# Early output projection: a third feature block for row block 4, and later slots for row blocks 4 to 7

A Trainium2 kernel in Tile, reviewed for correctness before it was run.

## The reference

~~~python
import math
import jax
import jax.numpy as jnp
from jax import lax
import numpy as np
D_MODEL = 1024
BATCH = 1
SEQ = 1024
DEPTH = 2
HEAD_DIM = 64
A_HEADS = 4
A_WIDTH = A_HEADS * HEAD_DIM
DILATED_PATTERNS = ((128, 1), (512, 4), (2048, 16))
ALIBI_MAX_EXP = 8.0
B_HEADS = 6
B_Q_RANK = 256
B_KV_RANK = 128
B_NOPE = 64
B_ROPE = 32
B_V = 64
B_QK = B_NOPE + B_ROPE
B_WIDTH = B_HEADS * B_V
C_HEADS = 6
C_KV_HEADS = 2
C_WIDTH = C_HEADS * HEAD_DIM
C_KV_WIDTH = C_KV_HEADS * HEAD_DIM
MIX_WIDTH = A_WIDTH + B_WIDTH + C_WIDTH
GRID_W = 64
ROPE_THETA = 10000.0
Q_BLOCK = 128
NORM_EPS = 1e-6
MASK_VALUE = -1e30
IN_SPLITS = (A_WIDTH, A_WIDTH, A_WIDTH, A_WIDTH,
             B_Q_RANK, B_KV_RANK, B_ROPE, B_WIDTH,
             C_WIDTH, C_KV_WIDTH, C_KV_WIDTH, C_WIDTH)
IN_COLS = sum(IN_SPLITS)
kernel_name = 'hybrid_dilated_mla_axial_gqa_encoder'
def rms_norm(x, g):
    x32 = x.astype(jnp.float32)
    y = x32 * lax.rsqrt(jnp.mean(x32 * x32, axis=-1, keepdims=True) + NORM_EPS)
    return (y * g.astype(jnp.float32)).astype(x.dtype)
def rope(x, pos):
    dr = x.shape[-1]
    half = dr // 2
    freqs = ROPE_THETA ** (-2.0 * jnp.arange(half, dtype=jnp.float32) / dr)
    ang = pos.astype(jnp.float32)[:, None] * freqs[None, :]
    cos = jnp.cos(ang)[:, None, :]
    sin = jnp.sin(ang)[:, None, :]
    x1 = x[..., :half].astype(jnp.float32)
    x2 = x[..., half:].astype(jnp.float32)
    return jnp.concatenate([x1 * cos - x2 * sin, x2 * cos + x1 * sin], axis=-1).astype(x.dtype)
def split_cols(proj):
    parts = []
    off = 0
    for w in IN_SPLITS:
        parts.append(proj[..., off:off + w])
        off += w
    return parts
def dense_attention(q, k, v):
    B, S, Hq, dk = q.shape
    Hkv = k.shape[2]
    G = Hq // Hkv
    dv = v.shape[-1]
    nblk = S // Q_BLOCK
    scale = dk ** -0.5
    qb = q.reshape(B, nblk, Q_BLOCK, Hkv, G, dk).transpose(1, 0, 2, 3, 4, 5)
    def one_block(qblk):
        s = jnp.einsum('bqkgd,bskd->bkgqs', qblk, k, preferred_element_type=jnp.float32) * scale
        p = jax.nn.softmax(s, axis=-1).astype(v.dtype)
        return jnp.einsum('bkgqs,bskd->bqkgd', p, v)
    out = lax.map(one_block, qb)
    return out.transpose(1, 0, 2, 3, 4, 5).reshape(B, S, Hq * dv)
def dilated_attention(q, k, v, slopes):
    B, S, H, hd = q.shape
    scale = hd ** -0.5
    outs = []
    lses = []
    for window, dil in DILATED_PATTERNS:
        half = window // (2 * dil)
        L = S // dil
        nb = -(-L // half)
        pad = nb * half - L
        def by_residue(a):
            return a.reshape(B, L, dil, H, hd)
        qd = jnp.pad(by_residue(q), ((0, 0), (0, pad), (0, 0), (0, 0), (0, 0)))
        qd = qd.reshape(B, nb, half, dil, H, hd)
        kp = jnp.pad(by_residue(k), ((0, 0), (half, pad + half), (0, 0), (0, 0), (0, 0)))
        vp = jnp.pad(by_residue(v), ((0, 0), (half, pad + half), (0, 0), (0, 0), (0, 0)))
        kp = kp.reshape(B, nb + 2, half, dil, H, hd)
        vp = vp.reshape(B, nb + 2, half, dil, H, hd)
        kw = jnp.concatenate([kp[:, :-2], kp[:, 1:-1], kp[:, 2:]], axis=2)
        vw = jnp.concatenate([vp[:, :-2], vp[:, 1:-1], vp[:, 2:]], axis=2)
        s = jnp.einsum('bnidhe,bnjdhe->bndhij', qd, kw, preferred_element_type=jnp.float32) * scale
        qi = jnp.arange(half)
        kj = jnp.arange(3 * half) - half
        delta = kj[None, :] - qi[:, None]
        key_pos = jnp.arange(nb)[:, None] * half + kj[None, :]
        valid = (jnp.abs(delta) <= half)[None] & ((key_pos >= 0) & (key_pos < L))[:, None, :]
        dist = (jnp.abs(delta) * dil).astype(jnp.float32)
        bias = -slopes[:, None, None] * dist[None]
        s = s + bias[None, None, None]
        s = jnp.where(valid[None, :, None, None], s, MASK_VALUE)
        m = jnp.max(s, axis=-1, keepdims=True)
        p = jnp.exp(s - m)
        den = jnp.sum(p, axis=-1, keepdims=True)
        o = jnp.einsum('bndhij,bnjdhe->bnidhe', (p / den).astype(v.dtype), vw)
        lse = (m + jnp.log(den))[..., 0]
        o = o.reshape(B, nb * half, dil, H, hd)[:, :L].reshape(B, S, H, hd)
        lse = lse.transpose(0, 1, 4, 2, 3).reshape(B, nb * half, dil, H)[:, :L].reshape(B, S, H)
        outs.append(o.astype(jnp.float32))
        lses.append(lse)
    w = jax.nn.softmax(jnp.stack(lses, axis=0), axis=0)
    out = jnp.sum(w[..., None] * jnp.stack(outs, axis=0), axis=0)
    return out.astype(q.dtype)
def setup_inputs(seed: int = 0) -> dict:
    key = jax.random.key(seed)
    ks = jax.random.split(key, 16)
    def nrm(k, shape, scale):
        return jax.random.normal(k, shape, jnp.float32) * scale
    def gain(k, shape):
        return 1.0 + 0.02 * jax.random.normal(k, shape, jnp.float32)
    return {
        'x': jax.random.normal(ks[0], (BATCH, SEQ, D_MODEL), jnp.float32),
        'norm_g': gain(ks[1], (DEPTH, D_MODEL)),
        'w_in': nrm(ks[2], (DEPTH, D_MODEL, IN_COLS), D_MODEL ** -0.5),
        'a_q_norm_g': gain(ks[3], (DEPTH, HEAD_DIM)),
        'a_k_norm_g': gain(ks[4], (DEPTH, HEAD_DIM)),
        'b_q_lat_norm_g': gain(ks[5], (DEPTH, B_Q_RANK)),
        'b_kv_lat_norm_g': gain(ks[6], (DEPTH, B_KV_RANK)),
        'w_b_q_up': nrm(ks[7], (DEPTH, B_Q_RANK, B_HEADS * B_QK), B_Q_RANK ** -0.5),
        'w_b_kv_up': nrm(ks[8], (DEPTH, B_KV_RANK, B_HEADS * (B_NOPE + B_V)), B_KV_RANK ** -0.5),
        'b_q_norm_g': gain(ks[9], (DEPTH, B_QK)),
        'b_k_norm_g': gain(ks[10], (DEPTH, B_QK)),
        'c_q_norm_g': gain(ks[11], (DEPTH, HEAD_DIM)),
        'c_k_norm_g': gain(ks[12], (DEPTH, HEAD_DIM)),
        'w_out': nrm(ks[13], (DEPTH, MIX_WIDTH, D_MODEL), MIX_WIDTH ** -0.5),
    }
def reference(x, norm_g, w_in, a_q_norm_g, a_k_norm_g, b_q_lat_norm_g, b_kv_lat_norm_g,
              w_b_q_up, w_b_kv_up, b_q_norm_g, b_k_norm_g, c_q_norm_g, c_k_norm_g, w_out):
    B, S, _ = x.shape
    t = jnp.arange(S)
    n_rows = S // GRID_W
    row = jnp.repeat(jnp.arange(n_rows), GRID_W)
    col = jnp.tile(jnp.arange(GRID_W), n_rows)
    slopes = 2.0 ** (-ALIBI_MAX_EXP * jnp.arange(1, A_HEADS + 1, dtype=jnp.float32) / A_HEADS)
    half_c = HEAD_DIM // 2
    for l in range(DEPTH):
        h = rms_norm(x, norm_g[l])
        proj = h @ w_in[l]
        (aq, ak, av, ag, bq_lat, bkv_lat, bk_pe, bg, cq, ck, cv, cg) = split_cols(proj)
        qa = rms_norm(aq.reshape(B, S, A_HEADS, HEAD_DIM), a_q_norm_g[l])
        ka = rms_norm(ak.reshape(B, S, A_HEADS, HEAD_DIM), a_k_norm_g[l])
        va = av.reshape(B, S, A_HEADS, HEAD_DIM)
        ya = dilated_attention(qa, ka, va, slopes).reshape(B, S, A_WIDTH) * jax.nn.silu(ag)
        qb = (rms_norm(bq_lat, b_q_lat_norm_g[l]) @ w_b_q_up[l]).reshape(B, S, B_HEADS, B_QK)
        kvb = (rms_norm(bkv_lat, b_kv_lat_norm_g[l]) @ w_b_kv_up[l]).reshape(B, S, B_HEADS, B_NOPE + B_V)
        k_nope = kvb[..., :B_NOPE]
        vb = kvb[..., B_NOPE:]
        k_pe = jnp.broadcast_to(bk_pe[:, :, None, :], (B, S, B_HEADS, B_ROPE))
        qb = rms_norm(qb, b_q_norm_g[l])
        kb = rms_norm(jnp.concatenate([k_nope, k_pe], axis=-1), b_k_norm_g[l])
        qb = jnp.concatenate([qb[..., :B_NOPE], rope(qb[..., B_NOPE:], t)], axis=-1)
        kb = jnp.concatenate([kb[..., :B_NOPE], rope(kb[..., B_NOPE:], t)], axis=-1)
        yb = dense_attention(qb, kb, vb) * jax.nn.silu(bg)
        qc = rms_norm(cq.reshape(B, S, C_HEADS, HEAD_DIM), c_q_norm_g[l])
        kc = rms_norm(ck.reshape(B, S, C_KV_HEADS, HEAD_DIM), c_k_norm_g[l])
        vc = cv.reshape(B, S, C_KV_HEADS, HEAD_DIM)
        qc = jnp.concatenate([rope(qc[..., :half_c], row), rope(qc[..., half_c:], col)], axis=-1)
        kc = jnp.concatenate([rope(kc[..., :half_c], row), rope(kc[..., half_c:], col)], axis=-1)
        yc = dense_attention(qc, kc, vc) * jax.nn.silu(cg)
        y = jnp.concatenate([ya, yb, yc], axis=-1)
        x = x + y @ w_out[l]
    return x
_drawn_inputs = setup_inputs
def setup_inputs(seed=0):
    import zlib
    import numpy as np
    out = dict(_drawn_inputs(seed))
    spreads = {}
    factors = {'norm_g': 8.0,
     'a_q_norm_g': 8.0,
     'a_k_norm_g': 8.0,
     'b_q_lat_norm_g': 8.0,
     'b_kv_lat_norm_g': 8.0,
     'b_q_norm_g': 8.0,
     'b_k_norm_g': 8.0,
     'c_q_norm_g': 8.0,
     'c_k_norm_g': 8.0}
    for name, (base, spread) in spreads.items():
        noise = np.random.default_rng([zlib.crc32(name.encode()), seed]).standard_normal(out[name].shape)
        drawn = base * np.exp(spread * noise) if base else spread * noise
        out[name] = jnp.asarray(drawn.astype(out[name].dtype))
    for name, factor in factors.items():
        out[name] = (out[name] * factor).astype(out[name].dtype)
    return out
~~~

## The kernel before

This version passed the check below.

Parts that the change does not touch are left out, as marked.

~~~python
import math
from contextlib import ExitStack
import concourse.bass as bass
import concourse.tile as tile
from concourse import mybir
from concourse._compat import with_exitstack
F32 = mybir.dt.float32
F32R = mybir.dt.float32r
I32 = mybir.dt.int32
AF = mybir.ActivationFunctionType
ALU = mybir.AluOpType
AX = mybir.AxisListType
P = 128
SEQ = 1024
NCH = SEQ // P
DEPTH = 2
EPS = 1e-6
RSQRT_SEED = 0x5F3759DF
BQK = 96
AH, BH, CH = 4, 6, 6
N_U = 28
EARLY = {2: (2, 3), 3: (2, 3), 4: (2, 3), 5: (2, 3, 4), 6: (2, 3, 4), 7: (2, 3, 4)}
def late(m):
    e = EARLY.get(m, ())
    n = e[0] if e else 4
    return tuple(range(n)), tuple(k for k in range(n, 8) if k not in e)
@with_exitstack
def hybrid_encoder(
    ctx: ExitStack,
    tc: tile.TileContext,
    x_t, norm_g, w_lat, w_v, w_a, w_c, w_g, w_q_up, w_kv_up, w_out,
    a_g, lat_g, b_g, c_g,
    ident_in, order_in, cosc_in, sinc_in, cosb_in, sinb_in, bias_in,
    out_t,
):
    nc = tc.nc
    V, G, A, T = nc.vector, nc.gpsimd, nc.scalar, nc.tensor
    cp = ctx.enter_context(tc.tile_pool(name="consts", bufs=1))
    sp = ctx.enter_context(tc.tile_pool(name="work", bufs=1))
    pp = ctx.enter_context(tc.tile_pool(name="psum", bufs=2, space=bass.MemoryType.PSUM))
    dp = ctx.enter_context(tc.tile_pool(name="scratch", bufs=1, space=bass.MemoryType.DRAM))
    ctx.enter_context(tc.manual_schedule(engines={mybir.EngineType.Activation}))
    uid = [0]
    def nm(s):
        uid[0] += 1
        return f"{s}_{uid[0]}"
    def U(dt=F32, shape=(P, SEQ)):
        return sp.tile(list(shape), dt, tag="U", name=nm("u"), bufs=N_U)
    def QB(dt=F32, shape=(P, 1152)):
        return sp.tile(list(shape), dt, tag="QB", name=nm("qb"), bufs=8)
    def H(dt=F32, shape=(P, 512)):
        return sp.tile(list(shape), dt, tag="H", name=nm("h"), bufs=6)
    def WR(dt=F32, shape=(P, 512)):
        return sp.tile(list(shape), dt, tag="Wr", name=nm("wr"), bufs=3)
    def WH(shape=(P, 512)):
        return sp.tile(list(shape), F32R, tag="Wh", name=nm("wh"), bufs=4)
    def WL(shape=(P, 512)):
        return sp.tile(list(shape), F32R, tag="Wl", name=nm("wl"), bufs=4)
    def SM(n, tag="sm", bufs=1, dt=F32):
        return sp.tile([P, n], dt, tag=tag, name=nm(tag), bufs=bufs)
    def PS():
        return pp.tile([P, 1024], F32, tag="S", name=nm("S"), bufs=2)
    def PT():
        return pp.tile([P, 512], F32, tag="T", name=nm("T"), bufs=4)
    def PA():
        return pp.tile([P, 512], F32, tag="T", name=nm("acc"), bufs=4)
    def f32(ap):
        return ap.bitcast(F32)
    ident = cp.tile([P, P], F32, name="ident")
    ones = cp.tile([P, P], F32, name="ones")
    V.memset(ones, 1.0)
    pick3 = cp.tile([P, 3], F32, name="pick3")
    V.memset(pick3, 0.0)
    for i, (a, b) in enumerate(((0, 64), (64, 96), (96, 128))):
        V.memset(pick3[a:b, i:i + 1], 1.0)
    cosc = cp.tile([P, NCH, 64], F32, name="cosc")
    sinc = cp.tile([P, NCH, 64], F32, name="sinc")
    cosb = cp.tile([P, NCH, 32], F32, name="cosb")
    sinb = cp.tile([P, NCH, 32], F32, name="sinb")
    def load_tables():
        nc.sync.dma_start(ident, ident_in)
        nc.sync.dma_start(cosb, cosb_in)
        nc.sync.dma_start(sinb, sinb_in)
        nc.sync.dma_start(cosc, cosc_in)
        nc.sync.dma_start(sinc, sinc_in)
    def rsqrt(x, n, tag):
        y = SM(n, tag + "y", 2)
        a = SM(n, tag + "a", 1)
        yi, xi = y.bitcast(I32), x.bitcast(I32)
        V.tensor_scalar(yi, xi, 1, None, ALU.logical_shift_right)
        V.tensor_scalar(yi, yi, -1, RSQRT_SEED, ALU.mult, ALU.add)
        for _ in range(3):
            V.tensor_tensor(a, y, y, ALU.mult)
            V.scalar_tensor_tensor(a, a, -0.5, x, ALU.mult, ALU.mult)
            V.scalar_tensor_tensor(y, a, 1.5, y, ALU.add, ALU.mult)
        return y
    def head_factors(ss, reps, n, r, r2, tag):
        m = NCH * reps
        t = SM(m, tag + "t", 1)
        if r is None:
            V.tensor_scalar(t, ss, 1.0 / n, EPS, ALU.mult, ALU.add)
            return rsqrt(t, m, tag)
        tv = t.rearrange("p (c h) -> p c h", h=reps)
        V.tensor_tensor(tv, ss.rearrange("p (c h) -> p c h", h=reps),
                        r2.unsqueeze(2).to_broadcast([P, NCH, reps]), ALU.mult)
        V.tensor_scalar(t, t, 1.0 / n, EPS, ALU.mult, ALU.add)
        y = rsqrt(t, m, tag)
        yv = y.rearrange("p (c h) -> p c h", h=reps)
        V.tensor_tensor(yv, yv, r.unsqueeze(2).to_broadcast([P, NCH, reps]), ALU.mult)
        return y
    flip = [0]
    def split(raw, hi, lo, eng=None):
        A.activation(hi, raw, AF.Copy)
        if eng is None:
            flip[0] ^= 1
            eng = V if flip[0] else G
        eng.tensor_tensor(lo, raw, f32(hi), ALU.subtract)
    class Stream:
        def __init__(self):
            self.todo, self.ready = [], []
        def add(self, src, shape, wide=False, eng=None):
            self.todo.append((src, shape, wide, eng))
        def fetch(self, depth):
            while self.todo and self.todo[0] and len(self.ready) < depth:
                src, shape, wide, eng = self.todo.pop(0)
                n = math.prod(shape[1:])
                raw = WR()[:, :n]
                if wide:
                    both = QB(F32R)
                    hi, lo = both[:, :n], both[:, n:2 * n]
                else:
                    hi, lo = WH()[:, :n], WL()[:, :n]
                view = raw
                if len(shape) == 3:
                    view = raw.rearrange("p (k c) -> p k c", c=shape[2])
                nc.sync.dma_start(view, src)
                split(raw, hi, lo, eng)
                self.ready.append((hi, lo))
        def hold(self):
            self.todo.append(None)
        def go_on(self):
            assert self.todo.pop(0) is None
        def next(self, depth=3):
            self.fetch(1)
            piece = self.ready.pop(0)
            self.fetch(depth)
            return piece
    ws = Stream()
    def x_prepare(k, x32, g_sb, xh, xl, parts=(slice(0, SEQ),)):
        hi, lo = U(F32R), U(F32R)
        for s in parts:
            A.activation(hi[:, s], x32[:, s], AF.Copy, scale=g_sb[:, k:k + 1])
            V.scalar_tensor_tensor(lo[:, s], x32[:, s], g_sb[:, k:k + 1], f32(hi[:, s]), ALU.mult, ALU.subtract)
        xh.append(hi)
        xl.append(lo)
    def x_square(k, x32, ss):
        if k == 0:
            A.activation(ss, x32, AF.Square)
        else:
            sq = QB()[:, :SEQ]
            A.activation(sq, x32, AF.Square)
            G.tensor_tensor(ss, ss, sq, ALU.add)
    def banks8():
        t0, t1, a0, a1 = PT(), PT(), PA(), PA()
        s0, s1 = PS(), PS()
        return [t0, t1, a0, a1, s0[:, :512], s0[:, 512:], s1[:, :512], s1[:, 512:]]
    def project(n, xh, xl, before=None, depth=3):
        bk = banks8()
        for k in range(8):
            if before is not None:
                before(k)
            wh, wl = ws.next(depth)
            for c in range(NCH):
                o = bk[c][:, :n]
                s = slice(c * P, (c + 1) * P)
                T.matmul(o, xh[k][:, s], wh, start=(k == 0), stop=False)
                T.matmul(o, xl[k][:, s], wh, start=False, stop=False)
                T.matmul(o, xh[k][:, s], wl, start=False, stop=(k == 7))
        return bk
    x_scr = dp.tile([SEQ, SEQ], F32, name="x_scr")
    def load_gains(l):
        g = {}
        g["x"] = sp.tile([P, 8], F32, tag="gx", name=nm("gx"), bufs=2)
        nc.sync.dma_start(g["x"], norm_g[l])
        return g
    def load_gains2(l, g):
        g["lat"] = sp.tile([P, 3], F32, tag="glat", name=nm("glat"), bufs=1)
        nc.sync.dma_start(g["lat"], lat_g[l])
        ga = g["a2"] = sp.tile([P, 2], F32, tag="ga", name=nm("ga"), bufs=1)
        for half in range(2):
            nc.sync.dma_start(ga[64 * half:64 * half + 64, :], a_g[l].rearrange("t d -> d t"))
        gb = g["b2"] = sp.tile([P, 2], F32, tag="gb", name=nm("gb"), bufs=1)
        V.memset(gb, 1.0)
        nc.sync.dma_start(gb[0:64, :], b_g[l, :, 0:64].rearrange("t d -> d t"))
        gpe = sp.tile([P, 2, 32], F32, tag="gpe", name=nm("gpe"), bufs=1)
        nc.sync.dma_start(gpe, b_g[l, :, 64:96].partition_broadcast(P))
        g["pe"] = gpe
        gc2 = g["c2"] = H()[:, :128].rearrange("p (t d) -> p t d", t=2)
        nc.sync.dma_start(gc2, c_g[l].partition_broadcast(P))
    def make_gains2(g):
        ga, gb, gc2 = g["a2"], g["b2"], g["c2"]
        gaq = sp.tile([P, 1], F32, tag="gaq", name=nm("gaq"), bufs=1)
        V.tensor_scalar(gaq, ga[:, 0:1], 0.125, None, ALU.mult)
        g["aq"], g["ak"] = gaq, ga[:, 1:2]
        gbq = sp.tile([P, 1], F32, tag="gbq", name=nm("gbq"), bufs=1)
        V.tensor_scalar(gbq, gb[:, 0:1], BQK ** -0.5, None, ALU.mult)
        g["bq"], g["bk"] = gbq, gb[:, 1:2]
        gc = sp.tile([P, 8, 64], F32, tag="gc", name=nm("gc"), bufs=1)
        V.tensor_scalar(gc[:, 0:6, :], gc2[:, 0:1, :].to_broadcast([P, 6, 64]), 0.125, None, ALU.mult)
        V.tensor_copy(gc[:, 6:8, :], gc2[:, 1:2, :].to_broadcast([P, 2, 64]))
        g["c"] = gc
    state = {}
    WARM, SK = 12, 3
    MV = 2
    LS, UL = (2, 3, 4), (3, 4, 5)
    stores = []
    def later(f):
# ... lines 218 to 221 left out
    def layer(l, xh, xl, ss, g, bg_x):
        qk_a = dp.tile([2, 4, P, SEQ], F32, name=nm("qk_a"))
        qc_a = dp.tile([2, 2, P, SEQ], F32, name=nm("qc_a"))
        qk_c = dp.tile([2, 4, P, SEQ], F32, name=nm("qk_c"))
        va = dp.tile([SEQ, AH, P], F32, name=nm("va"))
        vw = dp.tile([SEQ, AH, P], F32, name=nm("vw"))
        vc = dp.tile([SEQ, 2, P], F32, name=nm("vc"))
        vb = dp.tile([SEQ, BH, P], F32, name=nm("vb"))
        x_part = dp.tile([SEQ, SEQ], F32, name=nm("x_part"))
        gates = dp.tile([8, P, SEQ], F32, name=nm("gates"))
# ... lines 232 to 319 left out
        NV = 416
# ... lines 321 to 340 left out
        kpe = sp.tile([P, NCH, 32], F32, tag="kpe", name=nm("kpe"), bufs=1)
# ... lines 342 to 581 left out
        QT, KT, VT, TAB = {}, {}, {}, {}
# ... lines 583 to 598 left out
        LO, HI = slice(0, 64), slice(64, 128)
# ... lines 600 to 723 left out
        order = sp.tile([P, 264], F32, tag="gc", name=nm("order"), bufs=1)
# ... lines 725 to 736 left out
        def a_load_tab(h):
            tab = sp.tile([P, 768], F32, tag="tab", name=nm("tab"), bufs=2)
# ... lines 739 to 743 left out
        def a_s(h, m):
            if m == 0:
                Xa[h] = sp.tile([P, 2, 24], F32, tag="st", name=nm("st"), bufs=3)
# ... lines 747 to 824 left out
            Xa[h] = [sc, z]
        def a_x4p(h):
            sc, z = Xa[h]
            ps = PT()
            T.matmul(ps[:, 0:32], perm[:, 1, :], z[:, 0:32], start=True, stop=True)
            Xa[h] = [sc, ps]
        def a_x5(h):
            sc, ps = Xa[h]
            z, s2c = SM(64, "z", 1), SM(8, "s2c", 2)
            V.tensor_tensor(z[:, 0:32].rearrange("p (c b) -> p c b", b=4),
                            ps[:, 0:32].rearrange("p (c b) -> p c b", b=4),
                            pick[:, 0:1, :].to_broadcast([P, 8, 4]), ALU.mult)
            V.tensor_reduce(s2c, z[:, 0:32].rearrange("p (c b) -> p c b", b=4), op=ALU.add, axis=AX.X)
            Xa[h] = [sc, s2c]
        def a_norm_w(h, n):
            pt = Pa[h, n // 2][:, n % 2, :]
            a, b = (64 if n == 0 else 0), (192 if n == 7 else 256)
            G.tensor_scalar(pt[:, a:b], pt[:, a:b], Xa[h][0][:, n:n + 1], 1.0, ALU.mult, ALU.mult)
        def a_norm_c(h, n):
            pt = Pa[h, n // 2][:, n % 2, :]
            G.tensor_scalar(pt[:, 256:512], pt[:, 256:512], Xa[h][1][:, n:n + 1], 1.0, ALU.mult, ALU.mult)
        def a_t(h, i):
            ps = PT()
            def pw(n):
                return Pa[h, n // 2][:, n % 2, :]
            if i < 4:
                for kb in range(2):
                    for s in range(2):
                        o = kb * 256 + s * P
                        T.transpose(ps[:, o:o + P], pw(2 * i + s)[:, 256 + kb * P:256 + (kb + 1) * P], ident)
                PTs["a", h, i] = split_pt(ps)
                return
            blocks = ((1, 2), (3, 4), (5, 6), (7,))[i - 4]
            for x, b in enumerate(blocks):
                T.transpose(ps[:, x * 256:x * 256 + P], pw(b - 1)[:, 128:256], ident)
                T.transpose(ps[:, x * 256 + P:x * 256 + 256], pw(b)[:, 0:128], ident)
            if i < 7:
                PTs["a", h, i] = split_pt(ps)
                return
            T.transpose(ps[0:64, 256:384], pw(0)[:, 64:128], ident)
            T.transpose(ps[0:64, 384:512], pw(7)[:, 128:192], ident)
            ph, pl = WH(), WL()
            parts = ((slice(0, P), slice(0, 256)), (LO, slice(256, 512)))
            for rows, cols in parts:
                A.activation(ph[rows, cols], ps[rows, cols], AF.Copy)
            for rows, cols in parts:
                V.tensor_tensor(pl[rows, cols], ps[rows, cols], f32(ph[rows, cols]), ALU.subtract)
            PTs["a", h, i] = (ph, pl)
        def a_v(h, i):
            ph, pl = PTs.pop(("a", h, i))
            if i < 4:
                if i % 2 == 0:
                    accs["a", h, "c"] = PA()
                o = accs["a", h, "c"][LO, (i % 2) * 256:(i % 2) * 256 + 256]
                for kb in range(2):
                    w = Vcl[h][:, 2 * i + kb, :]
                    s = slice(kb * 256, kb * 256 + 256)
                    T.matmul(o, w[:, LO], ph[:, s], start=(kb == 0), stop=False)
                    T.matmul(o, w[:, LO], pl[:, s], start=False, stop=False)
                    T.matmul(o, w[:, HI], ph[:, s], start=False, stop=(kb == 1))
                if i % 2 == 1:
                    a_end(h, "c", i // 2)
                return
            if i == 4:
                accs["a", h, 0] = PA()
            if i == 5:
                accs["a", h, 1] = PA()
            def mm(half, q0, w, rows, cols, start=False, stop=False):
                o = accs["a", h, half][LO, q0 * P:q0 * P + (cols.stop - cols.start)]
                T.matmul(o, w[rows, LO], ph[rows, cols], start=start, stop=False, skip_group_check=True)
                T.matmul(o, w[rows, LO], pl[rows, cols], start=False, stop=False, skip_group_check=True)
                T.matmul(o, w[rows, HI], ph[rows, cols], start=False, stop=stop, skip_group_check=True)
            full = slice(0, P)
            if i == 4:
                mm(0, 0, Vs[h][:, 1, :], full, slice(0, 256), start=True)
                mm(0, 1, Vs[h][:, 2, :], full, slice(256, 512))
            elif i == 5:
                mm(0, 2, Vs[h][:, 3, :], full, slice(0, 256))
                mm(0, 3, Vs[h][:, 4, :], full, slice(256, 384))
                mm(1, 0, Vs[h][:, 4, :], full, slice(384, 512), start=True)
            elif i == 6:
                mm(1, 0, Vs[h][:, 5, :], full, slice(0, 256))
                mm(1, 1, Vs[h][:, 6, :], full, slice(256, 512))
            else:
                mm(0, 0, Vs[h][:, 0, :], LO, slice(256, 384), stop=True)
                mm(1, 2, Vs[h][:, 7, :], full, slice(0, 256))
                mm(1, 3, Vs[h][:, 8, :], LO, slice(384, 512), stop=True)
                a_end(h, 0, 0)
                a_end(h, 1, 1)
                for n in range(4):
                    Pa.pop((h, n))
        a_parts = {}
        def a_end(h, what, half):
            acc = accs.pop(("a", h, what))
            fc, par = feat(("a", h))
            if fc not in pairs:
                gate_load(fc)
            rows = slice(64 * par, 64 * par + 64)
            y = pairs[fc][0]
            if what == "c":
                A.activation(y[rows, half * 512:half * 512 + 512], acc[LO], AF.Copy)
            else:
                yv = y.rearrange("p (r s i) -> p s r i", r=4, s=2)[rows, half]
                V.tensor_tensor(yv, acc[LO].rearrange("p (i r) -> p r i", r=4), yv, ALU.add)
        Fw, Fx, Fp = {}, {}, {}
        def f_load(m):
            ks = EARLY[m]
            n = len(ks) * P
            raw = WR()[:, :n]
            if 2 * n <= 512:
                both = H(F32R)
                hi, lo = both[:, :n], both[:, n:2 * n]
            else:
                hi, lo = H(F32R)[:, :n], H(F32R)[:, :n]
            nc.sync.dma_start(raw.rearrange("p (k c) -> p k c", c=P), w_out[l, m, :, ks[0]:ks[-1] + 1, :])
            G.tensor_scalar(hi, raw, 1.0, 1.0, ALU.mult, ALU.mult)
            G.tensor_tensor(lo, raw, f32(hi), ALU.subtract)
            Fw[m] = (hi, lo)
            t = Fx[m] = U()
            nc.sync.dma_start(t, (x_t if l == 0 else x_scr)[m * P:(m + 1) * P, :])
        def f_mm(m, half):
            ps = Fp[m, half] = PT()
            hi, lo = Fw[m]
            s = slice(half * 512, half * 512 + 512)
            n = len(EARLY[m])
            for i, k in enumerate(EARLY[m]):
                w = slice(i * P, i * P + P)
                T.matmul(ps, hi[:, w], yh[k][:, s], start=(i == 0), stop=False)
                T.matmul(ps, hi[:, w], yl[k][:, s], start=False, stop=False)
                T.matmul(ps, lo[:, w], yh[k][:, s], start=False, stop=(i == n - 1))
        def f_add(m, half):
            t = Fx[m][:, half * 512:half * 512 + 512]
            V.tensor_tensor(t, Fp.pop((m, half)), t, ALU.add)
            if half:
                nc.sync.dma_start(x_part[m * P:(m + 1) * P, :], Fx.pop(m))
        base_a = 16 * BH
        LAG_D = 12
        AS0, AT0, AD, FB, GS, DV, AV = -15, 4, 4, -1, 4, 2, 2
        FA = (10, 14)
        ADD_DVE = [('c', h) for h in range(CH)]
        HI_POOL = ()
        OW, OF, ON, OP = 23, 15, 2, 4.5
        CHAIN = ((2, 6), (4, 4.5), (5, 0), (5, 1.5), (6, 0), (8, 4.5), (9, 0))
        start = {hd: 16 * i + (8 * AH + AT0 if hd[0] == "c" else 0) for i, hd in enumerate(heads)}
        at_slot = {}
        def put(s, f, pri=5):
            at_slot.setdefault(s, []).append((pri, len(at_slot.get(s, [])), f))
        for i, hd in enumerate(heads):
            for c in range(NCH):
                s = start[hd] + 2 * c - LAG_D
                put(s, lambda hd=hd, c=c: qk(hd, c), 4)
                put(s + 2, lambda hd=hd, c=c: soft(hd, c), 2)
                put(s + 3, lambda hd=hd, c=c: norm(hd, c), 0)
        last_dense = base_a - 2 - LAG_D
        def a_slot(k):
            return base_a + AS0 + AD * k // 2
        for h in range(AH):
            for m in range(4):
                s = a_slot(4 * h + m)
                put(s, lambda h=h, m=m: a_s(h, m), 8)
                put(s + 1, lambda h=h, m=m: a_exp(h, 2 * m), 3)
                put(s + 2, lambda h=h, m=m: a_exp(h, 2 * m + 1), 8)
            s = a_slot(4 * h + 3) + 1
            for (d, pri), f in zip(CHAIN, (a_x1, a_x1p, a_x2, a_x3, a_x4, a_x4p, a_x5)):
                put(s + d, lambda h=h, f=f: f(h), pri)
            t0 = base_a + AT0 + 8 * h
            for n in range(8):
                put(t0 - 2 + n // 2, lambda h=h, n=n: a_norm_c(h, n), 6)
            for i, ns in enumerate(((0, 1, 2), (3, 4), (5, 6), (7,))):
                for n in ns:
                    put(t0 + 2 + i, lambda h=h, n=n: a_norm_w(h, n), 6)
        for i, hd in enumerate(heads):
            for half in range(2):
                for j in range(8):
                    s = start[hd] + 8 * half + j
                    put(s, lambda hd=hd, half=half, j=j: tv_t(hd, half, j), 1)
                    put(s + DV, lambda hd=hd, half=half, j=j: tv_v(hd, half, j), 9)
                s = start[hd] + 8 * half + 8 + DV
                put(s, lambda hd=hd, half=half: tv_end(hd, half), 1)
                fc, par = feat(hd)
                if par:
                    d = FB if hd == ("b", BH - 1) else 0
                    put(s + 2 + d, lambda fc=fc, half=half: fin_gate(fc, half), 6)
                    put(s + 4 + d, lambda fc=fc, half=half: fin_split(fc, half), 6)
        for h in range(AH):
            for i in range(8):
                s = base_a + AT0 + 8 * h + i
                put(s, lambda h=h, i=i: a_t(h, i), 1)
                put(s + AV, lambda h=h, i=i: a_v(h, i), 5)
            if h % 2:
                for half in range(2):
                    put(base_a + AT0 + 8 * h + FA[0] + half, lambda h=h, half=half: fin_gate(h // 2, half), 6)
                    put(base_a + AT0 + 8 * h + FA[1] + half, lambda h=h, half=half: fin_split(h // 2, half), 6)
        F0, FN, FP, FL = -10, 5, 6.5, 8
        for i, m in enumerate(EARLY):
            s = base_a + F0 + FN * i
            put(s - FL, lambda m=m: f_load(m), 9)
            for half in range(2):
                put(s + 2 * half, lambda m=m, half=half: f_mm(m, half), FP)
                put(s + 2 * half + 1, lambda m=m, half=half: f_add(m, half), 6)
        turns = (-23, -22, -19, -17)
        for i, hd in enumerate(heads):
            kind, h = hd
            s = start[hd]
            if kind == "b":
                put(s - 18 if h else s - 6, lambda hd=hd: v_load(vb, hd), 8)
                for t in (0, 1):
                    for half in range(2):
                        put(s + turns[2 * t + half], lambda h=h, t=t, half=half: b_prep(h, t, half), 5)
                continue
            put(s - 22, lambda hd=hd: q_load(qk_c, hd, 0), 8)
            if h % 3 == 0:
                put(s - 20, lambda h=h: k_load(qk_c, ("c", h // 3), 3), 8)
                put(s - 18, lambda h=h: v_load(vc, ("c", h // 3)), 8)
        for h in range(AH):
            s = a_slot(4 * h)
            put(s - 8, lambda h=h: q_load(qk_a, ("a", h), 0), 8)
            put(s - 7, lambda h=h: k_load(qk_a, ("a", h), 2), 8)
            put(s - 6, lambda h=h: a_load_tab(h), 8)
            put(base_a + AT0 + 8 * h - 8, lambda h=h: a_load_v(h), 8)
        def slot(s):
            for _, _, f in sorted(at_slot.pop(s, []), key=lambda e: e[:2]):
                f()
        def slots(upto):
            while state["slot"] < upto:
                slot(state["slot"])
                state["slot"] += 1
        def last_gate():
            for half, u in enumerate(last_u):
                A.activation(u, u, AF.Silu)
                nc.sync.dma_start(gates[7, :, half * 512:half * 512 + 512], u)
        put(GS, last_gate, 7)
        state["slot"] = min(at_slot)
        def hook(m, k):
            slots(8 * (m - 7) + k - 9 + state["lead"])
        state["lead"] = 0
        for m in range(4, 8):
            gate(m, hook)
        run(1e9)
        flush(0)
        nxh, nxl = [], []
        nss = QB()[:, :SEQ] if l + 1 < DEPTH else None
        ng = load_gains(l + 1) if l + 1 < DEPTH else None
        def out_part(m, ps, w2, ks, halves=(0, 1)):
            for k in ks:
                piece = 0 if k in late(m)[0] else 1
                wh, wl = w2[piece]
                i = late(m)[piece].index(k)
                w = slice(i * P, i * P + P)
                for half in halves:
                    s = slice(half * 512, half * 512 + 512)
                    o = ps[half] if isinstance(ps, list) else ps[:, s]
                    T.matmul(o, wh[:, w], yh[k][:, s], start=(k == 0), stop=False)
                    T.matmul(o, wh[:, w], yl[k][:, s], start=False, stop=False)
                    T.matmul(o, wl[:, w], yh[k][:, s], start=False, stop=(k == 7))
        def out_half(m, ps, half):
            s = slice(half * 512, half * 512 + 512)
            xr = H()
            nc.sync.dma_start(xr, (x_part if m in EARLY else x_scr)[m * P:(m + 1) * P, s])
            V.tensor_tensor(xr, ps, xr, ALU.add)
            nc.sync.dma_start(out_t[m * P:(m + 1) * P, s], xr)
        def out_end(m, ps):
            xr = QB()[:, :SEQ]
            src = x_part if m in EARLY else x_t if l == 0 else x_scr
            nc.sync.dma_start(xr, src[m * P:(m + 1) * P, :])
            V.tensor_tensor(xr, ps, xr, ALU.add)
            if l + 1 < DEPTH:
                nc.sync.dma_start(x_scr[m * P:(m + 1) * P, :], xr)
                x_prepare(m, xr, ng["x"], nxh, nxl)
                x_square(m, xr, nss)
            else:
                nc.sync.dma_start(out_t[m * P:(m + 1) * P, :], xr)
        end = max(at_slot)
        put(end - OW, ws.go_on, 9)
        for i in range(3):
            put(end - OW + 2 * i, lambda i=i: ws.fetch(i + 1), 9)
        first = {}
        def out_first(m, k):
            if k == 0:
                first[m] = (PS(), [ws.next(), ws.next()])
            out_part(m, *first[m], [k])
        todo = [(m, k) for m in range(2) for k in range(7) if k in sum(late(m), ())]
        for i, (m, k) in enumerate(todo):
            put(min(end, end - OF + i * ON // 2), lambda m=m, k=k: out_first(m, k), OP)
        slots(end + 1)
        for m in range(2):
            out_part(m, *first[m], [7])
            out_end(m, first[m][0])
        for m in range(2, 8):
            if m == 7 and l + 1 == DEPTH:
                w2 = [ws.next(), ws.next()]
                both = [PT(), PT()]
                for half in range(2):
                    out_part(m, both, w2, sum(late(m), ()), (half,))
                    out_half(m, both[half], half)
                break
            ps = PS()
            out_part(m, ps, [ws.next(), ws.next()], sum(late(m), ()))
            out_end(m, ps)
        return nxh, nxl, nss, ng
    for l in range(DEPTH):
        for k in range(8):
            ws.add(w_lat[l, k * P:(k + 1) * P, :], (P, 384))
        for k in range(8):
            ws.add(w_v[l, k * P:(k + 1) * P, :], (P, 416))
        for k in range(8):
            ws.add(w_c[l, k * P:(k + 1) * P, :], (P, 512))
        for k in range(8):
            ws.add(w_a[l, k * P:(k + 1) * P, :], (P, 512))
        for m in range(8):
            for kh in range(2):
                ws.add(w_g[l, m, :, 4 * kh:4 * kh + 4, :], (P, 4, P))
        ws.hold()
        for m in range(8):
            for ks in late(m):
                ws.add(w_out[l, m, :, ks[0]:ks[-1] + 1, :], (P, len(ks), P), True, V if m >= MV else None)
    warm = PT()
    for _ in range(WARM):
        T.matmul(warm[:, :P], ones, ones, start=True, stop=True)
    HALVES = (slice(0, 512), slice(512, SEQ))
    g = {}
    xh, xl = [], []
    ss = QB()[:, :SEQ]
    loaded, done = [], [0]
    def x_load(k):
        while len(loaded) < min(k + 3, 8):
            i = len(loaded)
            t = QB()[:, :SEQ]
            for j, s in enumerate(HALVES if i == 0 else (slice(0, SEQ),)):
                nc.sync.dma_start(t[:, s], x_t[i * P:(i + 1) * P, s])
                if i == 0 and j == 0:
                    g.update(load_gains(0))
                    ws.fetch(1)
            loaded.append(t)
    def bring(k):
        x_load(k)
        while len(xh) < min(k + 2, 8):
            i = len(xh)
            x_prepare(i, loaded[i], g["x"], xh, xl, HALVES if i == 0 else (slice(0, SEQ),))
        while done[0] < (k if k < 7 else 8):
            x_square(done[0], loaded[done[0]], ss)
            done[0] += 1
    for l in range(DEPTH):
        xh, xl, ss, g = layer(l, xh, xl, ss, g, bring if l == 0 else None)
_INS = ["x_t", "norm_g", "w_lat", "w_v", "w_a", "w_c", "w_g", "w_q_up", "w_kv_up", "w_out",
        "a_g", "lat_g", "b_g", "c_g", "ident", "order", "cosc", "sinc", "cosb", "sinb", "bias"]
def _tables():
    import numpy as np
    t = np.arange(SEQ, dtype=np.float32)
    freqs = np.float32(10000.0) ** (np.float32(-2.0) * np.arange(16, dtype=np.float32) / np.float32(32))
    def rot(pos):
        ang = pos[:, None] * freqs[None, :]
        c, s = np.cos(ang), np.sin(ang)
        return np.concatenate([c, c], 1), np.concatenate([-s, s], 1)
    def lay(a):
        return np.ascontiguousarray(a.reshape(NCH, P, -1).transpose(1, 0, 2).astype(np.float32))
    cb, sb = rot(t)
    cr, sr = rot(np.floor(t / 64).astype(np.float32))
    cc, sc = rot(np.mod(t, 64).astype(np.float32))
    cosc = np.concatenate([cr, cc], 1)
    sinc = np.concatenate([sr, sc], 1)
    bias = np.full((AH, P, 768), -1e30, np.float32)
    q = np.arange(P)[:, None]
    k = np.arange(256)[None, :]
    kw = 64 * (k // 64) + 4 * (k % 16) + k % 64 // 16
    for h in range(AH):
        slope = 2.0 ** (-8.0 * (h + 1) / AH)
        d = np.abs(kw - 64 - q)
        bias[h, :, 0:256] = np.where(d <= 64, -slope * d, -1e30)
        for s in range(2):
            d = np.abs(k - (s * P + q))
            c = (d <= 64).astype(np.int64) + (d % 4 == 0)
            bias[h, :, 256 + 256 * s:512 + 256 * s] = np.where(
                c > 0, -slope * 4 * d + np.log(np.maximum(c, 1)), -1e30)
    p = np.arange(P)
    perm = (p[:, None] % 32 == p[None, :] // 4).astype(np.float32)
    pick = np.concatenate([p[:, None] // 32 == np.arange(4), p[:, None] % 4 == np.arange(4)], 1).astype(np.float32)
    return dict(ident=np.eye(P, dtype=np.float32), order=np.concatenate([perm, perm.T, pick], 1), cosc=lay(cosc), sinc=lay(sinc),
                cosb=lay(cb), sinb=lay(sb), bias=bias)
def _layout(x, norm_g, w_in, a_q_norm_g, a_k_norm_g, b_q_lat_norm_g, b_kv_lat_norm_g,
            w_b_q_up, w_b_kv_up, b_q_norm_g, b_k_norm_g, c_q_norm_g, c_k_norm_g, w_out):
    import numpy as np
    L = DEPTH
    w_in = np.asarray(w_in)
    w_out = np.asarray(w_out)
    kv = np.asarray(w_b_kv_up).reshape(L, P, BH, 2, 64).transpose(0, 1, 3, 2, 4).reshape(L, P, 768)
    gcols = np.concatenate([w_in[:, :, 768:1024], w_in[:, :, 1440:1824], w_in[:, :, 2464:2848]], 2)
    def blocks(w):
        return w.reshape(L, 8, P, 8, P).transpose(0, 3, 2, 1, 4)
    lat = np.concatenate([np.asarray(b_q_lat_norm_g), np.asarray(b_kv_lat_norm_g)], 1)
    d = dict(
# ... lines 1216 to 1232 left out
def kernel(**inputs):
# ... lines 1234 to 1238 left out
    for name, a in _layout(**inputs).items():
        arrays[f"in_{name}_dram"] = a
        args.append(nc.dram_tensor(f"in_{name}_dram", a.shape, mybir.dt.from_np(a.dtype), kind="ExternalInput").ap())
    args.append(nc.dram_tensor("out_0_dram", (SEQ, SEQ), F32, kind="ExternalOutput").ap())
# ... lines 1243 to 1247 left out
~~~

## The change

The output projection of some row blocks starts during attention: feature blocks that are already finished are multiplied by `w_out`, added to the residual and parked in `x_part`. This version moves feature block 4 of row block 4 into that early part, so the tail after attention has less matmul work. Block 4 is completed only near the end of the B heads, so the early work of row blocks 4 to 7 is moved four slots later. The split between early and late weights follows from `EARLY` through `late(m)`.

~~~diff
--- before.py
+++ after.py
@@ -18,9 +18,9 @@
 RSQRT_SEED = 0x5F3759DF
 BQK = 96
 AH, BH, CH = 4, 6, 6
 N_U = 28
-EARLY = {2: (2, 3), 3: (2, 3), 4: (2, 3), 5: (2, 3, 4), 6: (2, 3, 4), 7: (2, 3, 4)}
+EARLY = {2: (2, 3), 3: (2, 3), 4: (2, 3, 4), 5: (2, 3, 4), 6: (2, 3, 4), 7: (2, 3, 4)}
 def late(m):
     e = EARLY.get(m, ())
     n = e[0] if e else 4
     return tuple(range(n)), tuple(k for k in range(n, 8) if k not in e)
@@ -1016,9 +1016,9 @@
                     put(base_a + AT0 + 8 * h + FA[0] + half, lambda h=h, half=half: fin_gate(h // 2, half), 6)
                     put(base_a + AT0 + 8 * h + FA[1] + half, lambda h=h, half=half: fin_split(h // 2, half), 6)
         F0, FN, FP, FL = -10, 5, 6.5, 8
         for i, m in enumerate(EARLY):
-            s = base_a + F0 + FN * i
+            s = base_a + F0 + FN * i + (4 if i > 1 else 0)
             put(s - FL, lambda m=m: f_load(m), 9)
             for half in range(2):
                 put(s + 2 * half, lambda m=m, half=half: f_mm(m, half), FP)
                 put(s + 2 * half + 1, lambda m=m, half=half: f_add(m, half), 6)
~~~

## The check

The check is the build for the chip, then a run in the instruction-level simulator with its race detector on. The run must end, and the outputs must be finite and agree with the reference within bounds. The ways it can end:

A. it passes
B. a data race: two accesses to the same memory (SBUF, PSUM or DRAM) that nothing orders, a PSUM bank conflict among them
C. a semaphore race: a wait that different increments can meet, or an increment or clear that is not ordered with a wait and can change what the wait sees
D. deadlock or hang: instructions wait on each other for ever, whether the build finds the cycle, the simulator stops, or the run times out
E. NaN or inf turns up in an output or on the way
F. wrong values: finite, but they differ from the reference by more than the check allows
G. a read of memory that was never written or still holds another tile's data, or an access out of bounds
H. the build refuses the kernel: no space, an operand or instruction that the hardware rules do not allow, or a check of the builder such as low-precision accumulation
I. the chip stops the program with an error

## The review, before the run

**Is `yh[4]` ready?** This is the first place the change could break.
- `base_a` is 96 and head b5 starts at 80. `fin_split(4, half)` is put at `s + 4 + d` with s = 90 or 98 and d = -1, so it runs in slots 93 and 101.
- With the shift, `f_mm(4, 0)` runs in slot 100 and `f_mm(4, 1)` in slot 102. Both come after the write of the half they read.
- Without the four slots, the second half would have been read in slot 98, ahead of its write. The shift is needed, and it leaves a margin of one slot.
- Row blocks 5 to 7 move from 101/106/111 to 105/110/115, which only adds margin.

**Sum over features.** `late(4)` becomes (0, 1) and (5, 6, 7).
- Together with (2, 3, 4) this covers all eight blocks once.
- `out_part` starts at k = 0 and stops at k = 7; both remain late.
- Both late slices of `w_out` are contiguous. There are still two pieces per row block, so the two `ws.next()` calls match. The second piece needs 2 × 384 columns of a 1152-wide QB tile.

**H slots (6).** For m = 4, `2 * n` is now 768, so `f_load` takes two H tiles.
- Loads fall in slots 78, 83, 92, 97, 102 and 107. The last readers are in 88, 93, 102, 107, 112 and 117.
- Where a load and a last reader share a slot, `f_mm` (6.5) precedes `f_load` (9).
- Live H tiles after each load: 1, 2, 3, 4, 4, 4. The old peak was also 4. Two further H tiles held by unseen code would still fit.

**PSUM tag T (4 slots).** The shift changes how `f_mm` meets the A heads.
- Slot 107 ends with window accumulators 0 and 1 plus `f_mm(5, 1)`, three tiles.
- Slot 108 adds `a_t(1, 0)`, making four. Its split follows at once and frees it, then `a_x1p` takes the slot, again four. `f_add(5, 1)` follows.
- Slots 115 and 116 repeat this with `f_mm(7, 0)`.
- Slot 112 ends with `a_x4p`, the cluster accumulator and `f_mm(6, 1)`, three tiles. Slot 117 frees both window accumulators at priority 5, before `f_mm(7, 1)`.
- The count never exceeds four in program order. ACT runs in manual order, but the early projection puts no ACT instruction in the chain.

**U slots (28).** This place deserves the least trust, because several U users are not shown.
- `Fx` tiles for m = 4 to 7 now live over slots 92–103, 97–108, 102–113 and 107–118.
- Counted at the end of each slot, the count rises by one in slots 102, 107, 109–112 and 114–117, and falls in 88–91, 93–96, 98 and 103.
- In 102–117 the B heads' probabilities and V are no longer needed and block 4's gate work is done, while the loads for c0 begin only at 110.
- A rough tally (finished y, `Pa`, A operands, `Fx`) gives about 26 in slot 102, near the old figure for slot 98. A full pool alone only delays a load; a deadlock also needs every holder to wait on a later U tile.

**WR.** Each `f_load` raw tile is freed by two Pool instructions. The weight stream is on hold in these slots, so the three buffers suffice.

**DRAM ordering.** `f_add(4, 1)` stores `x_part` by slot 103, long before `out_end(4)` loads it. Tile orders both accesses, as for the other early blocks.

**Operands and banks.** `f_mm` writes 512 fp32 columns, one bank, as the Trainium skill's PSUM page requires. It has its own tile, with `start` at i = 0 and `stop` at the last of three. The 384-column slices already served m = 5, 6 and 7.

**Schedule end.** The last moved action is in slot 118, well before the C heads finish, so `end` and the weight restart do not move.

**Numerics.** Three split products per block remain; only the fp32 summation order changes.

Chances: A 85%, B 1%, C 1%, D 9%, E 0.5%, F 1%, G 1%, H 1%, I 0.5%.
Forecast: A.

## The result

The version passed the check.

## An earlier try

An earlier version of this change read memory that it had not written, or went out of bounds:

~~~text
RuntimeError: Attempt to read data for sbuf tensor u_1114_4829 (id: 856) accessed memory that's potentially conflicting with
  - u_975_4312 (line 48, id: 754)
~~~

From that version to this one:

~~~diff
--- before.py
+++ after.py
@@ -1011,19 +1011,19 @@
                 s = base_a + AT0 + 8 * h + i
                 put(s, lambda h=h, i=i: a_t(h, i), 1)
                 put(s + AV, lambda h=h, i=i: a_v(h, i), 5)
             if h % 2:
                 for half in range(2):
                     put(base_a + AT0 + 8 * h + FA[0] + half, lambda h=h, half=half: fin_gate(h // 2, half), 6)
                     put(base_a + AT0 + 8 * h + FA[1] + half, lambda h=h, half=half: fin_split(h // 2, half), 6)
         F0, FN, FP, FL = -10, 5, 6.5, 8
         for i, m in enumerate(EARLY):
-            s = base_a + F0 + FN * i + (2 if i > 1 else 0)
+            s = base_a + F0 + FN * i + (4 if i > 1 else 0)
             put(s - FL, lambda m=m: f_load(m), 9)
             for half in range(2):
                 put(s + 2 * half, lambda m=m, half=half: f_mm(m, half), FP)
                 put(s + 2 * half + 1, lambda m=m, half=half: f_add(m, half), 6)
         turns = (-23, -22, -19, -17)
         for i, hd in enumerate(heads):
             kind, h = hd
             s = start[hd]
             if kind == "b":
~~~

## Which parts matter

Each of these was run through the same check:

- the change without its part at lines 22 to 22 (from `EARLY = {2: (2, 3), 3: (2, 3), 4: (2, 3), 5: (2, 3, 4), 6: (2, 3, 4), `) of the kernel before: passed the check
- the change without its part at lines 1020 to 1020 (from `s = base_a + F0 + FN * i`) of the kernel before: read memory that it had not written, or went out of bounds ("RuntimeError: Attempt to read data for sbuf tensor u_1114_4829 (id: 856) accessed memory that's potentially conflicting with /   - u_975_4312 (line 48, id: 754)")

## Why

**The place that decides: the second half of feature block 4.** `f_mm(4, half)` now reads `yh[4][:, s]` and `yl[4][:, s]`. Those halves are finished by `fin_split(4, half)`.

- Head b5 starts at slot 80, with `base_a = 16 * BH` = 96 and `DV` = 2. The line `s = start[hd] + 8 * half + 8 + DV` gives 90 and 98. With `FB` = -1, `put(s + 4 + d, ...)` places the two splits in slots 93 and 101.
- For m = 4, i is 2, so the old line gives s = 96 - 10 + 10 = 96. The halves would be read in slots 96 and 98. The first is safe; the second comes three slots before its split.
- With `+ 2` the reads fall in slots 98 and 100. The second half is still one slot early.
- With `+ 4` they fall in slots 100 and 102, after slots 93 and 101.

Nothing else orders the pair the right way round. Tile derives dependencies from the order in which the code issues accesses. A read issued before the write of that half gets no wait for it, and the other half's write does not cover it. The slot table alone supplies this order.

**What the runs decide.** The new `EARLY` with no shift failed, and so did the earlier try with `+ 2`. Both reported a read of `u_1114_4829` in bytes that potentially conflict with `u_975_4312`. That fits a tile whose first half was written and whose second half still held an older tile's data. The shift without the new `EARLY` entry passed. With both parts the check passed. So the shift alone passes this check, and the third block of row block 4 is what needs it.

A shift of 3 would put the second read in slot 101 beside its split. The split has priority 6 and `FP` is 6.5, so code order would still be right there (not run).

**Row blocks 5 to 7.** They already used block 4. Row block 5 read its second half in slot 103, and now reads it in slot 107.

**Sum over blocks.** `late(4)` becomes (0, 1) and (5, 6, 7). With (2, 3, 4), every block is used once. `start=(k == 0)` and `stop=(k == 7)` in `out_part` still have their blocks, and there are still two weight pieces per row block. A gap or an overlap at block 4 should give finite wrong values (not run).

**Buffers.** `f_load(4)` now takes two H tiles, since 2 × 384 exceeds 512. After the loads in slots 78, 83, 92, 97, 102 and 107 the H tiles held by `f_load` number 1, 2, 3, 4, 4, 4, against `bufs=6`. In the T tag the count, as far as the lines show it, reaches four of four in slot 108: two window accumulators, `f_mm(5, 1)` and one short-lived tile at a time. The build found no slot deadlock.

**The partial sums in DRAM.** `f_add` stores `x_part` before `out_end` loads it in code order, as for the other early blocks.

**What is not settled.** The lines that create `yh[4]` and `yl[4]` are left out, so `u_1114_4829` cannot be named as one of them by counting. The spare room in the U tag is not shown either; the pass shows only that it sufficed. Whether the change saves time is not shown.

## On a chip

The pass does not show that the moved work shortens the run on a chip, nor that the chip's `float32r` products match the simulator's closely enough for the split scheme; nothing shown measures either. Each `f_mm` group opens with `start=(i == 0)` in its own bank, so it should not depend on accumulate bits left by an earlier kernel, which the Trainium skill's page "PSUM — Partial Sum Buffer" says persist on the chip; this rests on that page and the code.

## The review in hindsight

The forecast was right. The step that decided it was the slot count for feature block 4: "`fin_split(4, half)` is put at `s + 4 + d` with s = 90 or 98 and d = -1, so it runs in slots 93 and 101", set against reads in slots 100 and 102. Its claim that "Without the four slots, the second half would have been read in slot 98, ahead of its write" is borne out by the run with that part left out. The same count explains why `+ 2` failed.

On the ranking, the review said of the U slots "This place deserves the least trust" and gave D 9% and G 1%. The low G followed from its slot count, which was right for this version, though the margin is one slot in an order that only the slot table keeps. The two failing neighbours ended as G, which fits the second half of feature block 4. Its U figure of "about 26" was a rough tally that the shown lines cannot confirm.

## What to carry to other kernels

When a consumer in a hand-written slot schedule gains a new operand, compute the producer's last write slot for each part of that operand and the consumer's slot for the same part, with priorities inside a shared slot. Tile orders conflicting accesses as the code issues them, so a read issued too early is not repaired. Check the second half separately: here the first half was ready even with no shift, while shifts of 0 and 2 read the second half too soon and 4 did not.
